# A change to a kernel

A Trainium2 kernel in Tile. Each change is traced through the code before it is run; then its result is given, and at the end why.

## The inputs

From the reference program:

~~~python
D_MODEL = 1024
BATCH = 1
SEQ = 256
DEPTH = 2
N_MIXERS = 2
N_A = (DEPTH + 1) // 2
N_B = DEPTH // 2
SSM_EXPAND = 2
D_INNER = SSM_EXPAND * D_MODEL
SSM_HEAD_DIM = 64
SSM_HEADS = D_INNER // SSM_HEAD_DIM
SSM_GROUPS = 8
SSM_HPG = SSM_HEADS // SSM_GROUPS
SSM_STATE = 128
CONV_K = 4
CONV_DIM = D_INNER + 2 * SSM_GROUPS * SSM_STATE
SSM_IN_DIM = D_INNER + CONV_DIM + SSM_HEADS
NORM_GROUP = D_INNER // SSM_GROUPS
CHUNK = 128
DT_MIN = 0.001
DT_MAX = 0.1
MLA_HEADS = 16
Q_LORA = 384
KV_LORA = 256
QK_NOPE = 64
QK_ROPE = 32
V_DIM = 64
QK_DIM = QK_NOPE + QK_ROPE
MLA_IN_DIM = Q_LORA + KV_LORA + QK_ROPE
ROPE_THETA = 10000.0
Q_BLOCK = 128
D_FF = 2816
EPS = 1e-6
DEPTH_2 = 1
CHUNK_2 = 64
MLSTM_HEADS = 4
MLSTM_HD = D_MODEL // MLSTM_HEADS
MLSTM_W = MLSTM_HEADS * MLSTM_HD
DIFF_HEADS = 8
DIFF_HD = D_MODEL // (2 * DIFF_HEADS)
DIFF_W = DIFF_HEADS * 2 * DIFF_HD
RET_HEADS = 4
RET_HD = D_MODEL // RET_HEADS
RET_W = RET_HEADS * RET_HD
N_IN = sum(IN_SIZES)
def setup_inputs(seed=0):
    out = dict(first_inputs(seed))
    for name, value in second_inputs(seed + 1).items():
        if name != "x":
            out[name + "_2"] = value
    return out
def setup_inputs(seed=0):
    import zlib
    import numpy as np
    out = dict(_drawn_inputs(seed))
    spreads = {}
    factors = {'mla_q_a_norm': 6.337,
     'mla_q_norm': 6.525,
     'mla_k_norm': 6.452,
     'diff_lambda_2': 5.429,
     'diff_subln_2': 2.903}
    for name, (base, spread) in spreads.items():
        noise = np.random.default_rng([zlib.crc32(name.encode()), seed]).standard_normal(out[name].shape)
        drawn = base * np.exp(spread * noise) if base else spread * noise
        out[name] = __import__('jax').numpy.asarray(drawn.astype(out[name].dtype))
    for name, factor in factors.items():
        out[name] = (out[name] * factor).astype(out[name].dtype)
    return out
~~~

## The kernel

This version passes the check below. Parts that the changes do not touch are left out, as marked.

~~~python
import math
from contextlib import ExitStack
import numpy as np
import concourse.bacc as _bacc
import concourse.bass as bass
import concourse.tile as tile
from concourse import mybir
from concourse.bass_utils import run_bass_kernel_spmd as _run
F32 = mybir.dt.float32
F32R = mybir.dt.float32r
I32 = mybir.dt.int32
AF = mybir.ActivationFunctionType
ALU = mybir.AluOpType
AX = mybir.AxisListType
P = 128
S = 256
NT = S // P
D = 1024
DFF = 2816
EPS = 1e-6
BIG = 1e30
SLOT = 1032
_INS = [
# ... lines 24 to 30 left out
_WEIGHTS = [
# ... lines 32 to 36 left out
    def __init__(self, total):
        self.buf = np.empty(total, np.float32)
        self.off = 0
    def add(self, a):
        kt, n = a.shape[0] // P, a.shape[1]
        o, sz = self.off, a.size
        self.buf[o:o + sz].reshape(P, kt, n)[...] = a.reshape(kt, P, n).transpose(1, 0, 2)
        self.off += sz
        return o
class Columns:
    def __init__(self, rows):
        self.rows, self.parts, self.n, self.at = rows, [], 0, {}
    def add(self, name, a):
        a = np.asarray(a, np.float32).reshape(self.rows, -1)
        self.parts.append(a)
        self.at[name] = (self.n, a.shape[1])
        self.n += a.shape[1]
    def array(self):
        return np.ascontiguousarray(np.concatenate(self.parts, axis=1))
def pcol(v):
    v = np.asarray(v)
    k = v.shape[-1] // P
    return np.moveaxis(v.reshape(v.shape[:-1] + (k, P)), -1, 0)
# ... lines 60 to 103 left out
class Kernel:
    def __init__(self, ctx, tc, I, A, W, cols):
        self.tc, self.nc, self.I, self.A, self.W = tc, tc.nc, I, A, W
        self.c, self.r, self.g, self.b = cols
        self.n = 0
        pool = lambda name, bufs=1, **kw: ctx.enter_context(tc.tile_pool(name=name, bufs=bufs, **kw))
# ... lines 110 to 120 left out
    def nm(self, s):
        self.n += 1
        return f"{s}{self.n}"
    def slot(self, dt=F32, tag="s"):
        return self.st.tile([P, SLOT], dt, tag=tag, name=self.nm("slot"))
    def work(self, shape=(P, 512), tag="w", dt=F32, bufs=None):
        kw = {"bufs": bufs or {"w": 8, "h": 6}[tag]}
        return self.wk.tile(list(shape), dt, tag=tag, name=self.nm(tag), **kw)
    def small(self, n, tag=None, bufs=4):
        return self.sm.tile([P, n], F32, tag=tag or f"sm{n}", name=self.nm("sm"), bufs=bufs)
    def pacc(self):
        return self.acc.tile([P, 512], F32, tag="acc", name=self.nm("acc"))
    def paux(self):
        return self.aux.tile([P, 512], F32, tag="aux", name=self.nm("aux"))
    def col(self, name):
        o, n = self.c.at[name]
        return self.ct[:, o:o + n]
    def row(self, name):
        o, n = self.r.at[name]
        return self.rt[:, o:o + n]
    def unit(self, a, pool=False):
# ... lines 142 to 145 left out
        raw = self.raw.tile([P, 2048], F32, tag="raw", name=self.nm("raw"))
        h = self.wh.tile([P, 2048], F32R, tag="wh", name=self.nm("wh"))
        l = self.wl.tile([P, 2048], F32R, tag="wl", name=self.nm("wl"))
# ... lines 149 to 158 left out
    def mm3(self, out, lhs, rhs, start, stop):
        (lh, ll), (rh, rl) = lhs, rhs
        mm = self.nc.tensor.matmul
        mm(out, lhsT=lh, rhs=rh, start=start, stop=False)
        mm(out, lhsT=lh, rhs=rl, start=False, stop=False)
        mm(out, lhsT=ll, rhs=rh, start=False, stop=stop)
    def mm(self, out, lhsT, rhs, start=True, stop=True):
        self.nc.tensor.matmul(out, lhsT=lhsT, rhs=rhs, start=start, stop=stop)
    def tr(self, out, in_):
        k = in_.shape[0]
        self.nc.tensor.transpose(out=out, in_=in_, identity=self.col("ident")[:k, :k])
    def split(self, h, l, src, scale=None):
        nc = self.nc
        if scale is None:
            nc.scalar.activation(out=h, in_=src, func=AF.Copy)
            nc.vector.tensor_tensor(out=l, in0=src, in1=h.bitcast(F32), op=ALU.subtract)
        else:
            nc.scalar.activation(out=h, in_=src, func=AF.Copy, scale=scale)
            nc.vector.scalar_tensor_tensor(out=l, in0=src, scalar=scale, in1=h.bitcast(F32),
                                           op0=ALU.mult, op1=ALU.subtract)
    def tokens(self, accs, aT, units, n, last=1):
        K = sum(kt for kt, _ in units)
# ... lines 181 to 191 left out
    def kunits(self, a, kmax=4, pool=False):
        K = a.shape[0] // P
        return [(min(kmax, K - k), (lambda k=k: self.unit(a[k * P:min(K, k + kmax) * P], pool)))
                for k in range(0, K, kmax)]
    def features(self, ps, xT, a):
        U = self.unit(a)
        nf = a.shape[1] // P
        for f in range(nf):
            for k in range(8):
                w = (U[0][:, k, f * P:(f + 1) * P], U[1][:, k, f * P:(f + 1) * P])
                self.mm3(ps[:, f * S:(f + 1) * S], w, xT(k, None), k == 0, k == 7)
# ... lines 203 to 217 left out
    def norm(self, x, gain, by_token=False):
        nc = self.nc
        ss = self.small(4, "ss")
        H = [self.xt.tile([P, 4, S], F32R, tag="xh", name=self.nm("xh")) for _ in range(2)]
        L = [self.xt.tile([P, 4, S], F32R, tag="xl", name=self.nm("xl")) for _ in range(2)]
# ... lines 223 to 240 left out
        def xT(k, t):
            sl = slice(0, S) if t is None else slice(t * P, (t + 1) * P)
            return H[k // 4][:, k % 4, sl], L[k // 4][:, k % 4, sl]
        return xT, [r[:, t:t + 1] for t in range(NT)]
    def rows_of(self, r):
        nc = self.nc
        ps = self.paux()
        for t in range(NT):
            dg = self.work((P, S), "h")[:, :P]
            nc.vector.tensor_scalar(out=dg, in0=self.col("ident"), scalar1=r[t], scalar2=None, op0=ALU.mult)
            self.mm(ps[:, t * P:(t + 1) * P], self.ones, dg)
        rb = self.xt.tile([P, S], F32, tag="rb", bufs=1, name=self.nm("rb"))
        nc.vector.tensor_copy(out=rb, in_=ps[:, :S])
        return rb
    def scale_rows(self, out, ps, rb, nf):
        self.nc.vector.tensor_tensor(out=out.rearrange("p (f n) -> p f n", f=nf),
                                     in0=ps.rearrange("p (f n) -> p f n", f=nf),
                                     in1=rb.unsqueeze(1).to_broadcast([P, nf, S]), op=ALU.mult)
# ... lines 259 to 274 left out
    def setup(self, w0):
        nc, A = self.nc, self.A
        self.x = [self.xp.tile([P, D], F32, name=f"x{t}") for t in range(NT)]
        self.ct = self.const.tile([P, self.c.n], F32, name="ct")
        self.rt = self.const.tile([P, self.r.n], F32, name="rt")
# ... lines 280 to 282 left out
        for hf in range(2):
            for t in range(NT):
                sl = slice(hf * 512, (hf + 1) * 512)
                nc.sync.dma_start(out=self.x[t][:, sl], in_=A["x"][t * P:(t + 1) * P, sl])
            first.append(self.unit(w0[hf * S:(hf + 1) * S, :]))
        self.mhalf = self.const.tile([P, 64], F32, name="mhalf")
        nc.vector.memset(self.mhalf, -0.5)
        self.ones = self.const.tile([P, P], F32, name="ones")
        nc.vector.memset(self.ones, 1.0)
        self.trg = self.const.tile([P, P], F32R, name="trg")
        return [(2, lambda u=u: u) for u in first]
    def more_constants(self):
        nc, A = self.nc, self.A
        n0 = self.c.at["tri_le"][0]
        nc.sync.dma_start(out=self.ct[:, n0:], in_=A["cols"][:, n0:])
        nc.sync.dma_start(out=self.rt, in_=A["rows"].to_broadcast([P, self.r.n]))
        self.posi = self.const.tile([P, NT], I32, name="posi")
        nc.sync.dma_start(out=self.posi, in_=A["pos"].rearrange("o (t p) -> p (o t)", p=P))
# ... lines 301 to 332 left out
        def aT(k, t):
            hv, lv = gT[k // 4]
            return hv[:, k % 4, t * P:(t + 1) * P], lv[:, k % 4, t * P:(t + 1) * P]
        self.out_proj(aT, wd, post)
    def out_proj(self, aT, w, post):
        for hf in range(2):
            ps = [self.pacc() for _ in range(NT)]
            self.tokens(ps, aT, self.kunits(w[:, hf * 512:(hf + 1) * 512]), 512, last=1 + hf)
            post(hf, ps)
    def add_scaled(self, s):
        def post(hf, ps):
            for t in range(NT):
                xs = self.x[t][:, hf * 512:(hf + 1) * 512]
                self.nc.vector.scalar_tensor_tensor(out=xs, in0=ps[t], scalar=s, in1=xs, op0=ALU.mult, op1=ALU.add)
        return post
    def mamba(self, gain, w_in, w_out, post):
# ... lines 349 to 351 left out
        def gate(g):
            pz = [self.pacc() for _ in range(NT)]
            self.tokens(pz, xT, self.kunits(w_in[:, g * S:g * S + 512]), 512)
            o = self.slot()[:, :2 * 512].rearrange("p (t n) -> p t n", t=2)
            for t in range(NT):
                nc.scalar.activation(out=o[:, t, :], in_=pz[t], func=AF.Silu, scale=r[t])
            return o
        sz = gate(0)
        ps = self.pacc()
# ... lines 361 to 363 left out
        ps = self.paux()
        for t in range(NT):
            self.tr(ps[:, t * 32:(t + 1) * 32], dtf[:, t * P:(t + 1) * P])
        keep = lambda n, nm: self.st.tile([P, n], F32, tag=nm, bufs=1, name=nm)
        dt, da = keep(64, "dt"), keep(64, "da")
        two = lambda a: a.rearrange("p (c h) -> p c h", c=2)
# ... lines 370 to 376 left out
        ps = self.paux()
# ... lines 378 to 385 left out
        def decay(g):
            dc = self.slot()
            for c in range(2):
                R = self.slot(F32R)[:, :1024]
# ... lines 390 to 431 left out
        for _ in prev:
            pass
        def aT(k, t):
            q = oT[k // 8]
            i, kk = (k % 8) // 4, k % 4
            sl = slice(kk * S + t * P, kk * S + (t + 1) * P)
            return q[i][:, sl], q[2 + i][:, sl]
        self.out_proj(aT, w_out, post)
    def conv(self, out, u, w, f, b=None):
        V = self.nc.vector
        wc = lambda j: self.col(w)[:, 4 * f + j:4 * f + j + 1]
        if b is None:
            V.tensor_scalar(out=out, in0=u, scalar1=wc(3), scalar2=None, op0=ALU.mult)
        else:
            self.nc.scalar.activation(out=out, in_=u, func=AF.Identity, scale=wc(3), bias=self.col(b)[:, f:f + 1])
        for j in (1, 2, 3):
            V.scalar_tensor_tensor(out=out[:, j:], in0=u[:, :S - j], scalar=wc(3 - j), in1=out[:, j:],
                                   op0=ALU.mult, op1=ALU.add)
    def ssd(self, g, xbc, decay, dt, ex, sz, oT):
        nc, V = self.nc, self.nc.vector
        B, C = xbc[:, 0:S], xbc[:, S:2 * S]
        X = [xbc[:, 2 * S:3 * S], xbc[:, 3 * S:4 * S]]
# ... lines 454 to 457 left out
        ps = self.paux()
        for c in range(2):
            sl = slice(c * P, (c + 1) * P)
            self.mm(ps[:, sl], B[:, sl], C[:, sl])
        self.tr(ps[:, S:S + P], B[:, :P])
# ... lines 463 to 486 left out
        py = self.paux()
        for c in range(2):
            for h in range(4):
                sl = slice(c * S + h * 64, c * S + (h + 1) * 64)
                self.mm(py[:, sl], decay[:, c * 512 + h * P:c * 512 + (h + 1) * P], xdt[:, sl])
        st = self.work((P, S), "h")
# ... lines 493 to 509 left out
        for c in range(2):
            sl = slice(c * S, (c + 1) * S)
            V.tensor_scalar(out=xd[:, sl], in0=xd[:, sl], scalar1=rr[:, c:c + 1], scalar2=None, op0=ALU.mult)
        pt = self.paux()
# ... lines 514 to 517 left out
        for f in range(2):
            k = (2 * g + f) % 8
            sl = slice((k % 4) * S, (k % 4 + 1) * S)
            self.split(oT[k // 4][:, sl], oT[2 + k // 4][:, sl], pt[:, f * S:(f + 1) * S],
                       scale=self.col("ssm_norm")[:, 2 * g + f:2 * g + f + 1])
    def rope_tables(self):
# ... lines 524 to 526 left out
        c = lambda nm: self.const.tile([P, n], F32, name=nm)
# ... lines 528 to 560 left out
    def rotate(self, out, x, g, heads):
        V = self.nc.vector
        tb = [a.unsqueeze(2).to_broadcast([P, NT, heads, 16]) for a in self.rope[g]]
        x1, x2 = x[:, :, :, :16], x[:, :, :, 16:]
        w = self.work((P, S), "h")[:, :NT * heads * 16].rearrange("p (t h f) -> p t h f", t=NT, h=heads)
        V.tensor_tensor(out=out[:, :, :, :16], in0=x1, in1=tb[0], op=ALU.mult)
        V.tensor_tensor(out=w, in0=x2, in1=tb[1], op=ALU.mult)
        V.tensor_tensor(out=out[:, :, :, :16], in0=out[:, :, :, :16], in1=w, op=ALU.subtract)
        w = self.work((P, S), "h")[:, :NT * heads * 16].rearrange("p (t h f) -> p t h f", t=NT, h=heads)
        V.tensor_tensor(out=out[:, :, :, 16:], in0=x2, in1=tb[2], op=ALU.mult)
        V.tensor_tensor(out=w, in0=x1, in1=tb[3], op=ALU.mult)
        V.tensor_tensor(out=out[:, :, :, 16:], in0=out[:, :, :, 16:], in1=w, op=ALU.add)
# ... lines 573 to 580 left out
        hv, lv = (a[:, :nk * S].rearrange("p (k n) -> p k n", k=nk) for a in (h, l))
        ss = self.small(2)
        for t in range(NT):
            junk = self.work(tag="w")
            nc.scalar.activation(out=junk[:, :n], in_=src[t], func=AF.Square, accum_out=ss[:, t:t + 1])
            ps = self.paux()
            for i in range(nk):
                self.tr(ps[:, i * P:(i + 1) * P], src[t][:, i * P:(i + 1) * P])
            tmp = self.work(tag="w")[:, :n].rearrange("p (k n) -> p k n", k=nk)
            nc.vector.tensor_tensor(out=tmp, in0=ps[:, :n].rearrange("p (k n) -> p k n", k=nk),
                                    in1=gain.unsqueeze(2).to_broadcast([P, nk, P]), op=ALU.mult)
            self.split(hv[:, :, t * P:(t + 1) * P], lv[:, :, t * P:(t + 1) * P], tmp)
        rr = self.small(2)
        self.rsq(rr, ss, n, ss)
        def aT(k, t):
            return hv[:, k, t * P:(t + 1) * P], lv[:, k, t * P:(t + 1) * P]
        return aT, [rr[:, t:t + 1] for t in range(NT)]
    def heads_T(self, src, gain):
        o = self.slot()
        for hp in range(2):
            ps = self.paux()
            for i in range(2):
                for t in range(NT):
                    self.tr(ps[:96, i * S + t * P:i * S + (t + 1) * P], src[:, t, 2 * hp + i, :])
            self.nc.scalar.activation(out=o[:96, hp * 512:(hp + 1) * 512], in_=ps[:96, :], func=AF.Copy,
                                      scale=self.col(gain)[:96, :])
        return o[:96, :1024].rearrange("p (h n) -> p h n", h=4)
    def mla(self, gain, w_in, w_q, w_kv, w_out, post):
        nc, V = self.nc, self.nc.vector
        xT, r = self.norm(self.x, gain)
        cq = {}
        for i, c0, n in ((1, 384, 288), (0, 0, 384)):
            ps = [self.pacc() for _ in range(NT)]
            self.tokens(ps, xT, self.kunits(w_in[:, c0:c0 + n]), n)
            o = [self.work(tag="w")[:, :n] for _ in range(NT)]
            for t in range(NT):
                nc.scalar.activation(out=o[t], in_=ps[t][:, :n], func=AF.Copy, scale=r[t])
            cq[i] = o
            if i == 1:
                kvT_in, rkv = self.lora([a[:, :256] for a in cq[1]], 256, self.col("kva"))
        qT_in, rq = self.lora(cq[0], 384, self.col("qa"))
        wkv = w_kv.reshape(256, 16, 128)
        wk, wv = wkv[:, :, :64].reshape(256, 1024), wkv[:, :, 64:].reshape(256, 1024)
        vt = [self.slot() for _ in range(NT)]
        oT = [self.slot(F32R) for _ in range(4)]
        kr = self.st.tile([P, NT, 1, 32], F32, tag="kr", bufs=1, name="kr")
        qs, ks, ka, q, k, pr = {}, {}, {}, {}, {}, {}
        def rope_k():
            ss = self.small(2)
            for t in range(NT):
                junk = self.work(tag="w")
                nc.scalar.activation(out=junk[:, :32], in_=cq[1][t][:, 256:], func=AF.Square, accum_out=ss[:, t:t + 1])
            rk = self.small(2)
            self.rsq(rk, ss, 32, ss)
            kn = self.work((P, S), "h")[:, :64].rearrange("p (t h f) -> p t h f", t=NT, h=1)
            for t in range(NT):
                V.tensor_scalar(out=kn[:, t, 0, :], in0=cq[1][t][:, 256:], scalar1=rk[:, t:t + 1], scalar2=None,
                                op0=ALU.mult)
            self.rotate(kr, kn, "kr", 1)
        def Av(i):
            ps = [self.pacc() for _ in range(NT)]
            self.tokens(ps, kvT_in, self.kunits(wv[:, i * 512:i * 512 + 512]), 512)
            for t in range(NT):
                nc.scalar.activation(out=vt[t][:, i * 512:i * 512 + 512], in_=ps[t], func=AF.Copy, scale=rkv[t])
        def Ak(i):
            ps = [self.pacc() for _ in range(NT)]
            self.tokens(ps, kvT_in, self.kunits(wk[:, i * 512:i * 512 + 512]), 512)
            o, sq = self.slot()[:, :1024], self.slot()[:, :1024]
            self.evac_sq(ps, o, sq, rkv, 512)
            m, rs = self.small(16), self.small(16)
            V.tensor_reduce(out=m, in_=sq.rearrange("p (g n) -> p g n", n=64), axis=AX.X, op=ALU.add)
            self.rsq(rs, m, 64, m)
            ks[i] = o, rs
        def Bk(i):
            o, rs = ks.pop(i)
            for hh in range(2):
                a = self.slot()[:, :768].rearrange("p (t h d) -> p t h d", t=NT, h=4)
                k4 = o.rearrange("p (t h d) -> p t h d", t=NT, h=8)[:, :, hh * 4:hh * 4 + 4, :]
                rb = rs.rearrange("p (t h) -> p t h", t=NT)[:, :, hh * 4:hh * 4 + 4].unsqueeze(3)
                V.tensor_tensor(out=a[:, :, :, :64], in0=k4, in1=rb.to_broadcast([P, NT, 4, 64]), op=ALU.mult)
                nc.gpsimd.tensor_copy(out=a[:, :, :, 64:], in_=kr.to_broadcast([P, NT, 4, 32]))
                ka[2 * i + hh] = a
        def Ck(hb):
            k[hb] = self.heads_T(ka.pop(hb), "kn")
        def Aq(hb):
            ps = [self.pacc() for _ in range(NT)]
            self.tokens(ps, qT_in, self.kunits(w_q[:, hb * 384:(hb + 1) * 384]), 384)
            o, sq = self.slot()[:, :768], self.slot()[:, :768]
            self.evac_sq(ps, o, sq, rq, 384)
            s3, m, rs = self.small(24), self.small(16), self.small(16)
            V.tensor_reduce(out=s3, in_=sq.rearrange("p (g n) -> p g n", n=32), axis=AX.X, op=ALU.add)
            s3v = s3.rearrange("p (g i) -> p g i", i=3)
            V.tensor_tensor(out=m[:, :8], in0=s3v[:, :, 0], in1=s3v[:, :, 1], op=ALU.add)
            V.tensor_scalar(out=m[:, :8], in0=m[:, :8], scalar1=0.5, scalar2=None, op0=ALU.mult)
            V.tensor_copy(out=m[:, 8:], in_=s3v[:, :, 2])
            self.rsq(rs, m, 32, m)
            qs[hb] = o, rs
        def Bq(hb):
            o, rs = qs[hb]
            q4 = o.rearrange("p (t h d) -> p t h d", t=NT, h=4)
            b = lambda a, n: a.rearrange("p (t h) -> p t h", t=NT).unsqueeze(3).to_broadcast([P, NT, 4, n])
            V.tensor_tensor(out=q4[:, :, :, :64], in0=q4[:, :, :, :64], in1=b(rs[:, :8], 64), op=ALU.mult)
            qr = self.work((P, S), "h").rearrange("p (t h d) -> p t h d", t=NT, h=4)
            V.tensor_tensor(out=qr, in0=q4[:, :, :, 64:], in1=b(rs[:, 8:], 32), op=ALU.mult)
            self.rotate(q4[:, :, :, 64:], qr, "qr", 4)
            qs[hb] = q4
        def Cq(hb):
            q[hb] = self.heads_T(qs.pop(hb), "qn")
        def S1(hb):
            pr[hb] = self.mla_scores(q.pop(hb), k.pop(hb))
        def S2(hb):
            pr[hb] = self.mla_probs(*pr[hb])
        def S3(hb):
            self.mla_pv(hb, pr.pop(hb), vt, oT)
        Ak(0), Av(0), rope_k(), Aq(0), Bk(0), Aq(1), Bq(0), Ck(0), Ak(1), Cq(0), Bq(1), Av(1), Ck(1), S1(0), Cq(1)
        Aq(2), Bk(1), S2(0), S1(1), Aq(3), Bq(2), S3(0), S2(1), Ck(2), Cq(2), Bq(3), S3(1), S1(2), Ck(3), Cq(3)
        aT = self.slots_T(oT)
        acc = [[self.pacc() for _ in range(NT)] for _ in range(2)]
        def out(k0):
            for hf in range(2):
                U = self.unit(w_out[k0 * P:(k0 + 4) * P, hf * 512:(hf + 1) * 512], pool=True)
                for t in range(NT):
                    for i in range(4):
                        self.mm3(acc[hf][t], aT(k0 + i, t), (U[0][:, i, :], U[1][:, i, :]), k0 + i == 0, k0 + i == 7)
        out(0), S2(2), S1(3), S3(2), S2(3), S3(3), out(4)
        for hf in range(2):
            post(hf, acc[hf])
    def evac_sq(self, ps, out, sq, rr, n):
        for t in range(NT):
            sl = slice(t * n, (t + 1) * n)
            self.nc.scalar.activation(out=sq[:, sl], in_=ps[t][:, :n], func=AF.Square, scale=rr[t])
            self.nc.vector.tensor_scalar(out=out[:, sl], in0=ps[t][:, :n], scalar1=rr[t], scalar2=None, op0=ALU.mult)
    def mla_scores(self, q, k):
        nc, V = self.nc, self.nc.vector
        scale = 96 ** -0.5
        mask = self.col("mla_mask")
        mn, sm = self.small(8, "mn"), self.small(8, "sum")
        p = [self.work(tag="w"), self.slot()]
        pv = [p[0].rearrange("p (h n) -> p h n", h=4), p[1][:, :1024].rearrange("p (h n) -> p h n", h=4)]
        for t in range(NT):
            ke = (t + 1) * P
            per = 512 // ke
            for h in range(4):
                if h % per == 0:
                    ps = self.paux()
                sc = ps[:, (h % per) * ke:(h % per + 1) * ke]
                self.mm(sc, q[:, h, t * P:(t + 1) * P], k[:, h, :ke])
                i = t * 4 + h
                V.tensor_tensor_reduce(out=pv[t][:, h, :], in0=sc, in1=mask[:, S - ke:], scale=-scale, scalar=3e38,
                                       op0=ALU.add, op1=ALU.min, accum_out=mn[:, i:i + 1])
                nc.scalar.activation(out=pv[t][:, h, :], in_=pv[t][:, h, :], func=AF.Exp, scale=-1.0,
                                     bias=mn[:, i:i + 1], accum_out=sm[:, i:i + 1])
        return pv, sm
    def mla_probs(self, pv, sm):
        nc, V = self.nc, self.nc.vector
        rs = self.small(8)
        V.reciprocal(out=rs, in_=sm)
        pT = {}
        for t in range(NT):
            for h in range(4):
                V.tensor_scalar(out=pv[t][:, h, :], in0=pv[t][:, h, :], scalar1=rs[:, t * 4 + h:t * 4 + h + 1],
                                scalar2=None, op0=ALU.mult)
            for kb in range(t + 1):
                ps = self.paux()
                for h in range(4):
                    self.tr(ps[:, h * P:(h + 1) * P], pv[t][:, h, kb * P:(kb + 1) * P])
                o = self.work(tag="w")
                nc.scalar.activation(out=o, in_=ps, func=AF.Copy)
                pT[t, kb] = o
        return pT
    def mla_pv(self, hb, pT, vt, oT):
        po = self.paux()
        for i in range(2):
            for t in range(NT):
                for kb in range(t + 1):
                    for hh in range(2):
                        h = 2 * i + hh
                        c = (4 * hb + h) * 64
                        self.mm(po[hh * 64:(hh + 1) * 64, i * S + t * P:i * S + (t + 1) * P], vt[kb][:, c:c + 64],
                                pT[t, kb][:, h * P:(h + 1) * P], kb == 0, kb == t)
        kk = 2 * hb
        sl = slice((kk % 4) * S, (kk % 4) * S + 512)
        self.split(oT[kk // 4][:, sl], oT[2 + kk // 4][:, sl], po)
    def gates(self, g8, hst):
        nc, V = self.nc, self.nc.vector
        lf, c = self.small(8, "lf"), self.small(8, "cc")
        t4 = lambda a: a.rearrange("p (t h) -> p t h", t=NT)
        for t in range(NT):
            V.tensor_scalar(out=lf[:, 4 * t:4 * t + 4], in0=g8[t][:, 4:], scalar1=-1.0, scalar2=None, op0=ALU.mult)
        self.softplus(lf, lf)
        V.tensor_scalar(out=lf, in0=lf, scalar1=-1.0, scalar2=None, op0=ALU.mult)
        ps = self.paux()
        self.mm(ps[:, 0:4], self.col("tri_le"), lf[:, 0:4])
        self.mm(ps[:, 4:8], self.ones, lf[:, 0:4], True, False)
        self.mm(ps[:, 4:8], self.col("tri_le"), lf[:, 4:8], False, True)
        b = self.small(8, "bb")
        V.tensor_copy(out=b, in_=ps[:, :8])
        for t in range(NT):
            V.tensor_tensor(out=c[:, 4 * t:4 * t + 4], in0=g8[t][:, :4], in1=b[:, 4 * t:4 * t + 4], op=ALU.subtract)
        ps = self.paux()
        for t in range(NT):
            self.tr(ps[:4, t * P:(t + 1) * P], c[:, 4 * t:4 * t + 4])
        cT = self.work((P, S), "h")
        V.tensor_copy(out=cT[:4, :], in_=ps[:4, :S])
        cm = self.work((P, S), "h")
        V.tensor_tensor_scan(out=cm[:4, :], data0=cT[:4, :], data1=cT[:4, :], initial=0.0, op0=ALU.max, op1=ALU.max)
        ps = self.paux()
        for t in range(NT):
            self.tr(ps[:, 4 * t:4 * t + 4], cm[:4, t * P:(t + 1) * P])
        guard = self.st.tile([P, 8], F32, tag="guard", bufs=1, name="guard")
        V.tensor_tensor(out=guard, in0=ps[:, :8], in1=b, op=ALU.add)
        nc.scalar.activation(out=guard, in_=guard, func=AF.Exp, scale=-1.0)
        Wt = []
        for hp in range(2):
            w = self.slot()[:, :768]
            ps = self.paux()
            for i in range(2):
                h = 2 * hp + i
                self.mm(ps[:, i * S:(i + 1) * S], self.col("ident")[:4, h:h + 1].to_broadcast([4, P]), cm[:4, :])
            for i in range(2):
                h = 2 * hp + i
                V.scalar_tensor_tensor(out=w[:, i * 384:i * 384 + S], in0=ps[:, i * S:(i + 1) * S],
                                       scalar=c[:, h:h + 1], in1=self.col("big_gt"), op0=ALU.subtract, op1=ALU.max)
                V.scalar_tensor_tensor(out=w[:, i * 384 + S:(i + 1) * 384], in0=ps[:, i * S + P:(i + 1) * S],
                                       scalar=c[:, 4 + h:5 + h], in1=self.col("big_gt")[:, :P],
                                       op0=ALU.subtract, op1=ALU.max)
            nc.scalar.activation(out=w, in_=w, func=AF.Exp, scale=-1.0)
            Wt += [w[:, :384], w[:, 384:]]
        return Wt, guard
    def qk_scores(self, b):
        q, k = [b[:, :S], b[:, S:2 * S]], [b[:, 2 * S:3 * S], b[:, 3 * S:4 * S]]
        ps = self.paux()
        for d in range(2):
            self.mm(ps[:, :S], k[d][:, :P], q[d], d == 0, d == 1)
        for d in range(2):
            self.mm(ps[:, S:S + P], k[d][:, P:], q[d][:, P:], d == 0, d == 1)
        return ps[:, :384]
    def head_out(self, o, h, oT):
        ps = self.paux()
        for f in range(2):
            for t in range(NT):
                self.tr(ps[:, f * S + t * P:f * S + (t + 1) * P], o[:, t * S + f * P:t * S + (f + 1) * P])
        kk = 2 * h
        sl = slice((kk % 4) * S, (kk % 4) * S + 512)
        self.split(oT[kk // 4][:, sl], oT[2 + kk // 4][:, sl], ps)
    def slots_T(self, oT):
        def aT(k, t):
            sl = slice((k % 4) * S + t * P, (k % 4) * S + (t + 1) * P)
            return oT[k // 4][:, sl], oT[2 + k // 4][:, sl]
        return aT
    def tok_block(self, xT, w):
        ps = [self.pacc() for _ in range(NT)]
        self.tokens(ps, xT, self.kunits(w), w.shape[1])
        return ps
    def qk_pair(self, xT, rb, w, out, conv=None):
        ps = self.pacc()
        self.features(ps, xT, w)
        if conv is None:
            self.scale_rows(out, ps, rb, 2)
            return
        u, v = self.work(tag="w"), self.work(tag="w")
        self.scale_rows(u, ps, rb, 2)
        for i in range(2):
            self.conv(v[:, i * S:(i + 1) * S], u[:, i * S:(i + 1) * S], "mconv", conv + i)
        self.nc.scalar.activation(out=out, in_=v, func=AF.Silu)
    def block2(self, gain, w, w_m, w_d, w_r, w_out, post):
        nc, V = self.nc, self.nc.vector
        off, o = {}, 0
        for nme, sz in zip(("mq", "mk", "mv", "mo", "mi", "mf", "dq", "dk", "dv", "rq", "rk", "rv", "rg", "gates"),
                           (D, D, D, D, 4, 4, D, D, D, D, D, D, D, 3 * D)):
            off[nme], o = o, o + sz
        cols = lambda nme, a, n: w[:, off[nme] + a:off[nme] + a + n]
        xT, r = self.norm(self.x, gain)
        rb = self.rows_of(r)
        r2 = self.small(2, "r2")
        rh = []
        for t in range(NT):
            V.tensor_scalar(out=r2[:, t:t + 1], in0=r[t], scalar1=0.5, scalar2=None, op0=ALU.mult)
            rh.append(r2[:, t:t + 1])
        va = [self.slot().rearrange("p (h n) -> p h n", h=4) for _ in range(NT)]
        for t in range(NT):
            V.memset(va[t][:, :, 256:257], 1.0)
        wmv = np.concatenate([cols("mi", 0, 8), cols("mv", 0, D)], 1)
        g8 = []
        for i in range(3):
            ps = self.tok_block(xT, wmv[:, 344 * i:344 * i + 344])
            for t in range(NT):
                if i == 0:
                    g = self.small(8, "g8")
                    V.scalar_tensor_tensor(out=g, in0=ps[t][:, :8], scalar=r[t], in1=self.row("gate_bias"),
                                           op0=ALU.mult, op1=ALU.add)
                    g8.append(g)
# ... lines 873 to 884 left out
        def pairs(n, q, k, conv=False):
            def f0():
                qk[n] = self.slot()
                self.qk_pair(xT, rb, q, qk[n][:, :512], 2 * n[1] if conv else None)
            def f1():
                self.qk_pair(xT, rb, k, qk[n][:, 512:1024], 8 + 2 * n[1] if conv else None)
            return [f0, f1]
        def tok(n, w, func, scale, then=None):
            def f():
                ps = self.tok_block(xT, w)
                tk[n] = self.slot()
                for t in range(NT):
                    nc.scalar.activation(out=tk[n][:, t * 512:(t + 1) * 512], in_=ps[t], func=func, scale=scale[t])
                if then is not None:
                    then(tk[n])
            return f
        def sig(a):
            V.tensor_scalar(out=a[:, :1024], in0=a[:, :1024], scalar1=0.5, scalar2=0.5, op0=ALU.mult, op1=ALU.add)
        def mlstm(h, oT):
            sc = self.qk_scores(qk.pop(("m", h)))
            pm = self.work(tag="w")
            V.scalar_tensor_tensor(out=pm[:, :384], in0=sc, scalar=1.0 / 16, in1=Wt[h], op0=ALU.mult, op1=ALU.mult)
            yield
            num = [self.paux() for _ in range(NT)]
# ... lines 909 to 930 left out
            yield
            self.head_out(hm, h, oT)
        def ret(h, oT):
            sc = self.qk_scores(qk.pop(("r", h)))
            pm = self.work(tag="w")
            V.tensor_tensor(out=pm[:, :384], in0=sc, in1=mk[h // 2][:, (h % 2) * 384:(h % 2 + 1) * 384], op=ALU.mult)
            yield
            ps = self.paux()
            vr = tk["rv", h // 2]
            vh = [vr[:, t * 512 + (h % 2) * S:t * 512 + (h % 2 + 1) * S] for t in range(NT)]
            self.mm(ps[:, :S], pm[:, :P], vh[0])
            self.mm(ps[:, S:], pm[:, P:S], vh[0], True, False)
            self.mm(ps[:, S:], pm[:, S:S + P], vh[1], False, True)
            ss, rr = self.small(2), self.small(2)
            for t in range(NT):
                junk = self.work((P, S), "h")
                nc.scalar.activation(out=junk, in_=ps[:, t * S:(t + 1) * S], func=AF.Square, accum_out=ss[:, t:t + 1])
            self.rsq(rr, ss, S, ss)
            hr = self.work(tag="w")
            sg = tk["rg", h // 2]
            for t in range(NT):
                V.scalar_tensor_tensor(out=hr[:, t * S:(t + 1) * S], in0=ps[:, t * S:(t + 1) * S], scalar=rr[:, t:t + 1],
                                       in1=sg[:, t * 512 + (h % 2) * S:t * 512 + (h % 2 + 1) * S],
                                       op0=ALU.mult, op1=ALU.mult)
            yield
            self.head_out(hr, h, oT)
        def diff(hp, oT):
            b = qk.pop(("d", hp))
            vd, bias = tk["dv", hp // 2], db[hp // 2]
            st = []
            for i in range(2):
                h = 2 * hp + i
                st.append(self.diff_scores(b[:, i * S:(i + 1) * S], b[:, 512 + i * S:512 + (i + 1) * S],
                                           bias[:, (h % 4) * S:(h % 4 + 1) * S]))
                if i == 0:
                    yield
            st[0] = self.diff_probs(*st[0], lamt)
            yield
            st[1] = self.diff_probs(*st[1], lamt)
            vh = lambda i: [vd[:, t * 512 + ((2 * hp + i) % 4) * P:t * 512 + ((2 * hp + i) % 4 + 1) * P] for t in range(NT)]
            st[0] = self.diff_pv(st[0], vh(0))
            yield
            st[1] = self.diff_pv(st[1], vh(1))
            yield
            pd = self.paux()
            for i in range(2):
                for t in range(NT):
                    self.tr(pd[:, i * S + t * P:i * S + (t + 1) * P], st[i][:, t * P:(t + 1) * P])
            kk = 2 * hp
            sl = slice((kk % 4) * S, (kk % 4) * S + 512)
            self.split(oT[kk // 4][:, sl], oT[2 + kk // 4][:, sl], pd, scale=self.subln)
        mk = [self.slot() for _ in range(2)]
        o0 = self.b.at["ret"][0]
        for i in range(2):
            nc.gpsimd.dma_start(out=mk[i][:, :768], in_=self.A["cols2"][:, o0 + 768 * i:o0 + 768 * i + 768])
        db = {}
        o1 = self.b.at["diff"][0]
        def bias(i):
            def f():
                db[i] = self.slot()
                nc.gpsimd.dma_start(out=db[i][:, :1024], in_=self.A["cols2"][:, o1 + 1024 * i:o1 + 1024 * i + 1024])
            return f
        new = lambda: [self.slot(F32R) for _ in range(4)]
        oM = new()
        oR, oD = [], []
        lamt = self.lam()
        items = []
        for h in range(4):
            f = pairs(("m", h), cols("mq", 256 * h, 256), cols("mk", 256 * h, 256), True)
            if h % 2 == 0:
                f.append(tok(("mo", h // 2), cols("mo", 256 * h, 512), AF.Tanh, rh, sig))
            items.append((f, lambda h=h: mlstm(h, oM)))
        for h in range(4):
            f = pairs(("r", h), cols("rq", 256 * h, 256), cols("rk", 256 * h, 256))
            if h % 2 == 0:
                f.append(tok(("rv", h // 2), cols("rv", 256 * h, 512), AF.Copy, r))
                f.append(tok(("rg", h // 2), cols("rg", 256 * h, 512), AF.Silu, r))
            if h == 0:
                f.append(lambda: oR.extend(new()))
            items.append((f, lambda h=h: ret(h, oR)))
        mrg = lambda wg, a, ww, first: [(lambda hf=hf: self.merge(xT, rh, cols("gates", wg, D), self.slots_T(a), ww, y,
                                                                  first, hf)) for hf in range(2)]
        for hp in range(4):
            f = pairs(("d", hp), cols("dq", 256 * hp, 256), cols("dk", 256 * hp, 256))
            if hp % 2 == 0:
                f.append(tok(("dv", hp // 2), cols("dv", 256 * hp, 512), AF.Copy, r))
                f.append(bias(hp // 2))
            if hp == 0:
                f = mrg(0, oM, w_m, True) + f
                f.append(lambda: oD.extend(new()))
            items.append((f, lambda hp=hp: diff(hp, oD)))
        last = mrg(2 * D, oR, w_r, False)
        for f in items[0][0]:
            f()
        prev = iter(())
        for i, (_, mkgen) in enumerate(items):
            fills = items[i + 1][0] if i + 1 < len(items) else last
            cur = mkgen()
            fi = iter(fills)
            n = 0
            while True:
                live = [next(prev, 0), next(cur, 0)] if n else [next(cur, 0)]
                n += 1
                f = next(fi, None)
                if f is not None:
                    f()
                if f is None or n >= 3:
                    break
            for f in fi:
                next(cur, 0), f()
            for _ in prev:
                pass
            prev = cur
        for _ in prev:
            pass
        for f in mrg(D, oD, w_d, False):
            f()
        H = [self.xt.tile([P, 4, S], F32R, tag="xh", name=self.nm("xh")) for _ in range(2)]
        L = [self.xt.tile([P, 4, S], F32R, tag="xl", name=self.nm("xl")) for _ in range(2)]
        for hf in range(2):
            for t in range(NT):
                ps = self.paux()
                for i in range(4):
                    self.tr(ps[:, i * P:(i + 1) * P], y[t][:, hf * 512 + i * P:hf * 512 + (i + 1) * P])
                self.split(H[hf][:, :, t * P:(t + 1) * P], L[hf][:, :, t * P:(t + 1) * P],
                           ps.rearrange("p (k n) -> p k n", k=4), scale=0.5)
        yT = lambda k, t: (H[k // 4][:, k % 4, t * P:(t + 1) * P], L[k // 4][:, k % 4, t * P:(t + 1) * P])
        self.out_proj(yT, w_out, post)
    def lam(self):
        nc, V = self.nc, self.nc.vector
        lm, l2 = self.row("lam"), self.small(4, "lam")
        for i in range(2):
            j = self.work((P, S), "h")
            V.tensor_tensor_reduce(out=j[:, :64], in0=lm[:, 128 * i:128 * i + 64], in1=lm[:, 128 * i + 64:128 * i + 128],
                                   scale=1.0, scalar=0.0, op0=ALU.mult, op1=ALU.add, accum_out=l2[:, i:i + 1])
        nc.scalar.activation(out=l2[:, :2], in_=l2[:, :2], func=AF.Exp)
        V.tensor_tensor(out=l2[:, 2:3], in0=l2[:, 0:1], in1=l2[:, 1:2], op=ALU.subtract)
        V.tensor_scalar(out=l2[:, 2:3], in0=l2[:, 2:3], scalar1=0.8 - 0.6, scalar2=None, op0=ALU.add)
        V.tensor_scalar(out=l2[:, 3:4], in0=self.col("subln"), scalar1=1.0 - (0.8 - 0.6), scalar2=None, op0=ALU.mult)
        self.subln = l2[:, 3:4]
        return l2[:, 2:3]
    def diff_scores(self, q, k, bias):
        nc, V = self.nc, self.nc.vector
        mn, sm = self.small(4, "dmn"), self.small(4, "dsm")
        p = [self.work((P, S), "h"), self.work(tag="w")]
        for t in range(NT):
            ke = (t + 1) * P
            ps = self.paux()
            for c in range(2):
                sl = slice(c * 64, (c + 1) * 64)
                sc, pc, i = ps[:, c * ke:(c + 1) * ke], p[t][:, c * ke:(c + 1) * ke], 2 * t + c
                self.mm(sc, q[sl, t * P:(t + 1) * P], k[sl, :ke])
                V.tensor_tensor_reduce(out=pc, in0=sc, in1=bias[:, S - ke:], scale=-0.125, scalar=3e38,
                                       op0=ALU.add, op1=ALU.min, accum_out=mn[:, i:i + 1])
                nc.scalar.activation(out=pc, in_=pc, func=AF.Exp, scale=-1.0, bias=mn[:, i:i + 1],
                                     accum_out=sm[:, i:i + 1])
        return p, sm
    def diff_probs(self, p, sm, lam):
        nc, V = self.nc, self.nc.vector
        rs = self.small(4, "drs")
        V.reciprocal(out=rs, in_=sm)
        ps = self.paux()
        for t in range(NT):
            ke = (t + 1) * P
            p1, p2 = p[t][:, :ke], p[t][:, ke:2 * ke]
            V.tensor_scalar(out=p2, in0=p2, scalar1=rs[:, 2 * t + 1:2 * t + 2], scalar2=lam, op0=ALU.mult, op1=ALU.mult)
            V.scalar_tensor_tensor(out=p1, in0=p1, scalar=rs[:, 2 * t:2 * t + 1], in1=p2, op0=ALU.mult, op1=ALU.subtract)
            for kb in range(t + 1):
                self.tr(ps[:, (t + kb) * P:(t + kb + 1) * P], p1[:, kb * P:(kb + 1) * P])
        aT = self.work(tag="w")
        nc.scalar.activation(out=aT[:, :384], in_=ps[:, :384], func=AF.Copy)
        return aT
    def diff_pv(self, aT, v):
        nc, V = self.nc, self.nc.vector
        po = self.paux()
        self.mm(po[:, :P], aT[:, :P], v[0])
        self.mm(po[:, P:S], aT[:, P:S], v[0], True, False)
        self.mm(po[:, P:S], aT[:, S:S + P], v[1], False, True)
        ss, rr = self.small(2), self.small(2)
        for t in range(NT):
            junk = self.work((P, S), "h")
            nc.scalar.activation(out=junk[:, :P], in_=po[:, t * P:(t + 1) * P], func=AF.Square, accum_out=ss[:, t:t + 1])
        self.rsq(rr, ss, P, ss)
        od = self.work((P, S), "h")
        for t in range(NT):
            V.tensor_scalar(out=od[:, t * P:(t + 1) * P], in0=po[:, t * P:(t + 1) * P], scalar1=rr[:, t:t + 1],
                            scalar2=None, op0=ALU.mult)
        return od
    def merge(self, xT, rh, wg, aT, w, y, first, hf):
        nc, V = self.nc, self.nc.vector
        sl = slice(hf * 512, (hf + 1) * 512)
        pg = self.tok_block(xT, wg[:, sl])
        th = [self.work(tag="w") for _ in range(NT)]
        for t in range(NT):
            nc.scalar.activation(out=th[t], in_=pg[t], func=AF.Tanh, scale=rh[t])
        po = self.tok_block(aT, w[:, sl])
        for t in range(NT):
            out = y[t][:, sl] if first else th[t]
            V.scalar_tensor_tensor(out=out, in0=th[t], scalar=1.0, in1=po[t], op0=ALU.add, op1=ALU.mult)
            if not first:
                nc.gpsimd.tensor_tensor(out=y[t][:, sl], in0=y[t][:, sl], in1=th[t], op=ALU.add)
    def add_normed(self, gname, out=False):
        nc, V = self.nc, self.nc.vector
        keep = {}
        def post(hf, ps):
            if hf == 0:
                o0 = self.g.at[gname][0]
                keep["g"] = self.slot()[:, :D]
                nc.gpsimd.dma_start(out=keep["g"], in_=self.A["rows2"][:, o0:o0 + D].to_broadcast([P, D]))
                keep["ss"] = self.small(4, "ss")
                keep["pg"] = [self.slot()[:, :D] for _ in range(NT)]
            g, ss, pg = keep["g"], keep["ss"], keep["pg"]
            sl = slice(hf * 512, (hf + 1) * 512)
            for t in range(NT):
                junk = self.work(tag="w")
                nc.scalar.activation(out=junk, in_=ps[t], func=AF.Square, accum_out=ss[:, 2 * t + hf:2 * t + hf + 1])
                V.scalar_tensor_tensor(out=pg[t][:, sl], in0=ps[t], scalar=32.0, in1=g[:, sl], op0=ALU.mult, op1=ALU.mult)
                if hf == 0:
                    continue
                s1, rr = self.small(1, "s1"), self.small(1, "s1")
                V.tensor_scalar(out=s1, in0=ss[:, 2 * t:2 * t + 1], scalar1=ss[:, 2 * t + 1:2 * t + 2], scalar2=D * EPS,
                                op0=ALU.add, op1=ALU.add)
                nc.gpsimd.tensor_tensor(out=rr, in0=s1, in1=self.mhalf[:, :1], op=ALU.pow)
                for h in range(2):
                    s2 = slice(h * 512, (h + 1) * 512)
                    xs = self.x[t][:, s2]
                    V.scalar_tensor_tensor(out=xs, in0=pg[t][:, s2], scalar=rr, in1=xs, op0=ALU.mult, op1=ALU.add)
                    if out:
                        nc.sync.dma_start(out=self.A["out"][t * P:(t + 1) * P, s2], in_=xs)
        return post
    def run(self, upto):
        I = self.I
        first = self.setup(I["ffn_w_gate"][0, 0, :512, :512])
        o, n = self.c.at["gains"]
        G = lambda i: self.ct[:, o + 8 * i:o + 8 * i + 8]
        o2 = self.c.at["gains2"][0]
        G2 = lambda i: self.ct[:, o2 + 8 * i:o2 + 8 * i + 8]
        half = self.add_scaled(0.5)
        F = lambda i, j: (I["ffn_w_gate"][i, j], I["ffn_w_up"][i, j], I["ffn_w_down"][i, j], half)
        stages = [
            lambda: (self.ffn(G(0), *F(0, 0), first=first), self.rope_tables()),
            lambda: self.mamba(G(1), I["ssm_w_in"][0], I["ssm_w_out"][0], self.add_scaled(1.0)),
            lambda: self.ffn(G(2), *F(0, 1)),
            lambda: self.ffn(G(3), *F(1, 0)),
            lambda: self.mla(G(4), I["mla_w_in"][0], I["mla_w_q_b"][0], I["mla_w_kv_b"][0], I["mla_w_out"][0],
                             self.add_scaled(1.0)),
            lambda: self.ffn(G(5), *F(1, 1)),
            lambda: self.block2(G2(0), I["w_in_2"][0], I["w_mlstm_out_2"][0], I["w_diff_out_2"][0],
                                I["w_ret_out_2"][0], I["w_out_2"][0], self.add_normed("g1")),
            lambda: self.ffn(G2(2), I["w_ffn_in_2"][0][:, :DFF], I["w_ffn_in_2"][0][:, DFF:], I["w_ffn_out_2"][0],
                             self.add_normed("g3", True), by_token=True),
        ]
        for s in stages[:upto]:
            s()
        if upto < len(stages):
            for t in range(NT):
                self.nc.sync.dma_start(out=self.A["out"][t * P:(t + 1) * P, :], in_=self.x[t])
def build(inputs, upto=99):
    I = {k: np.asarray(inputs[k]) for k in _INS}
    cols = constants(I)
    total = sum(I[k].size for k in _WEIGHTS) + 96 * D
    W = Weights(total)
    arrays = {"cols": cols[0].array(), "rows": cols[1].array(), "rows2": cols[2].array(),
              "cols2": cols[3].array(), "x": np.ascontiguousarray(I["x"].reshape(S, D)),
              "pos": np.ascontiguousarray(I["positions"]).astype(np.int32, copy=False)}
    nc = _bacc.Bacc("TRN2", target_bir_lowering=False, num_devices=1)
    A = {k: nc.dram_tensor(k, a.shape, mybir.dt.from_np(a.dtype), kind="ExternalInput").ap()
         for k, a in arrays.items()}
    A["w"] = nc.dram_tensor("w", (total,), F32, kind="ExternalInput").ap()
    A["out"] = nc.dram_tensor("out", (S, D), F32, kind="ExternalOutput").ap()
    with tile.TileContext(nc) as tc, ExitStack() as ctx:
        k = Kernel(ctx, tc, I, A, W, cols)
        k.run(upto)
    arrays["w"] = W.buf
    return nc, arrays, W.off == total
def kernel(**inputs):
    nc, arrays, full = build(inputs)
    assert full
    r = _run(nc, [arrays], core_ids=[0])
    return r.results[0]["out"].reshape(1, S, D)
~~~

## The check

Each version is built for the chip and then run in the instruction-level simulator with its race detector on. The run must end, and the outputs must be finite and agree with the reference within bounds. A version can fail by a data race, a semaphore race, a deadlock, NaN or inf, wrong values, a read of memory that it has not written, or a refusal by the build. The simulator fills memory that was never written with NaN and refuses most reads of bytes that still belong to an earlier tile. Tile gives a tile its slot at its first write; tiles of one tag take their slots in the order in which the code first writes them, while other ready work may be reordered; a deadlock over slots is found when the kernel is built.

## Change 1, to the kernel above

~~~diff
--- before.py
+++ after.py
@@ -723,8 +723,9 @@
             for h in range(4):
                 if h % per == 0:
                     ps = self.paux()
+                    for i in range(per):
+                        self.mm(ps[:, i * ke:(i + 1) * ke], q[:, h + i, t * P:(t + 1) * P], k[:, h + i, :ke])
                 sc = ps[:, (h % per) * ke:(h % per + 1) * ke]
-                self.mm(sc, q[:, h, t * P:(t + 1) * P], k[:, h, :ke])
                 i = t * 4 + h
                 V.tensor_tensor_reduce(out=pv[t][:, h, :], in0=sc, in1=mask[:, S - ke:], scale=-scale, scalar=3e38,
                                        op0=ALU.add, op1=ALU.min, accum_out=mn[:, i:i + 1])
@@ -1078,8 +1079,9 @@
             ps = self.paux()
             for c in range(2):
                 sl = slice(c * 64, (c + 1) * 64)
+                self.mm(ps[:, c * ke:(c + 1) * ke], q[sl, t * P:(t + 1) * P], k[sl, :ke])
+            for c in range(2):
                 sc, pc, i = ps[:, c * ke:(c + 1) * ke], p[t][:, c * ke:(c + 1) * ke], 2 * t + c
-                self.mm(sc, q[sl, t * P:(t + 1) * P], k[sl, :ke])
                 V.tensor_tensor_reduce(out=pc, in0=sc, in1=bias[:, S - ke:], scale=-0.125, scalar=3e38,
                                        op0=ALU.add, op1=ALU.min, accum_out=mn[:, i:i + 1])
                 nc.scalar.activation(out=pc, in_=pc, func=AF.Exp, scale=-1.0, bias=mn[:, i:i + 1],
~~~

### Trace

1. The hunks.
- Hunk 1, `mla_scores`: the score matmuls of all heads sharing one `paux` tile are issued right after `ps = self.paux()`. The per-head `self.mm(sc, ...)` is removed. It touches PSUM tag "aux", `q`, `k`, and reuses the name `i`.
- Hunk 2, `diff_scores`: the `c` loop is split, so both matmuls come before both reduce/Exp pairs. It touches tag "aux", `q[sl]` and `k[sl]` with `sl` at partitions 0:64 and 64:128.

2. Hunk 1 indices.
- t=0: ke=128, per=4, and only h=0 allocates. i=0..3 write columns 0:128, 128:256, 256:384, 384:512 from heads 0..3. `sc` for h reads `(h%4)*128`, which matches.
- t=1: ke=256, per=2. h=0 writes heads 0 and 1 at 0:256 and 256:512. h=2 takes a new tile and writes heads 2 and 3. h=3 reads columns 256:512, which hold head 3.
- The largest `h + i` is 3, inside the four heads of `heads_T`. Each tile is 512 fp32, one 2 KiB bank.

3. Does the reused `i` corrupt the `mn` and `sm` columns? `i = t * 4 + h` is assigned after the inner loop and before the reduce, so the columns still run 0..7.

4. Do several `start=True` matmuls in one bank damage each other? Each is a complete group (`start=True, stop=True` by default). The Trainium skill, "PSUM — Partial Sum Buffer", states that a first matmul clears written-bits over the bank, not data. Nothing accumulates afterwards, so the earlier columns stay readable with their values. This holds for both hunks.

5. Neighbours on TensorE in hunk 1. `heads_T` returns `o[:96, :1024]`, so every `lhsT` and `rhs` starts at partition 0 with K=96. All the back-to-back matmuls use the same row position, and matmuls complete in program order. The vector reads of `sc` follow all writes to the bank, through Tile's dependency on `ps`. Hunk 1 holds no unordered pair.

6. Hunk 2 indices. At t=0, c=0 writes columns 0:128 and c=1 writes 128:256. At t=1 they write 0:256 and 256:512. The second loop does not use `sl`, and `sc`, `pc`, `i = 2*t + c` are unchanged. The addressed data is the same as before.

7. Row positions in hunk 2. `q` and `k` are `b[:, i*S:(i+1)*S]` and `b[:, 512+i*S:...]` of a 128-partition slot. c=0 contracts partitions 0:64 and c=1 contracts partitions 64:128. The Trainium skill, "TensorE: Matmul & The Clock Gate", says the row tile follows the operands' start partition and that matmuls in distinct row groups run concurrently, a few nanoseconds apart. These are row tiles at 0 and 64. Both outputs cover partitions 0:128 of the same `ps`, so they share one bank in all four quadrants.

8. What separated the two before? The old order was matmul c=0, then `V.tensor_tensor_reduce(... in0=sc ...)` reading the bank, then matmul c=1. Tile serializes same-bank accesses of two engines within a tensor. The reduce waited for matmul c=0, and matmul c=1 waited for the reduce. That chain through VectorE kept the two row tiles apart.

9. What separates them now? The loop issues `self.mm(ps[:, c * ke:(c + 1) * ke], q[sl, ...], k[sl, :ke])` twice with no other access to `ps` in between. The column ranges are disjoint, so no data dependency exists, and two TensorE instructions under Tile get queue order only. Queue order fixes the start and end order but allows overlap in time. The Trainium skill, "PSUM — Partial Sum Buffer", states that different row tiles may not access the same bank at once, that software must synchronise them, and that such writes raised the collision error at 4 or more fp32 columns. Here the widths are 128 and 256. The pair is a bank conflict that nothing orders, first met at hp=0, head 0, t=0.

10. Do similar lines in the passing code contradict this? `mla_pv` writes `po[hh*64:(hh+1)*64, ...]`, which are column tiles on disjoint quadrants with K=128, and those are allowed. They are a different case from row tiles.

11. Slots and space. The count and order of `paux`, `work` and `small` allocations are unchanged, and what the hoist adds ahead of a tile's readers is only that tile's matmuls, so no slot cycle arises. The pool sizes sit in the omitted `__init__` lines and do not bear on this. Operands keep their engines and memories.

12. Weighing. Hunk 1 is sound. Hunk 2 removes the VectorE read that ordered two row-tile matmuls into one bank, and the unordered pair exists on every schedule. Whether the build or the race detector reports it first is not shown in the printed lines. The fault itself is a PSUM bank conflict, so the forecast is a data race in `diff_scores`.

Verdict before the run: it fails with a data race (chance of passing: 17 in 100).

### Result

The version failed with a data race.

~~~text
PsumBankConflict: PSUM bank conflict (core 0): PE WRITE(aux1799_11649) and the earlier PE WRITE(aux1799_11649) both use PSUM bank 7, partitions 0-31, and nothing orders them: the earlier instruction is PE instruction #7182 and engine PE is only synchronized with PE instructions through #7133. PSUM collision: two Tensor Engine matmuls from different row tiles (stationary operands at SBUF partitions 0 and 64, tiling mode 64x128) write the same PSUM bank quadrant (partitions 0-127 and 0-127) without ordering. The PE array runs different row tiles of one tiling mode concurrently; on trn2 this is NRT error 1004 (PSUM_COLLISION) at 4 or more fp32 columns per matmul and silently wrong sums at 1-2 columns.
Prior Instruction I-11650 :  PE Matmult wait:S[DVE_49]>=1335 out=[dt.float32@aux1799_11649_set:[[512, 128], [1, 128]]] in=[dt.float32@slot1772_11453_set+512:[[1032, 64], [1, 128]], dt.float32@slot1772_11453_set:[[1032, 64], [1, 128]]] start_tensor_calc=True stop_tensor_calc=True tile_size=(64, 128) tile_position=(0, 0) 
Current Instruction I-11651 :  PE Matmult out=[dt.float32@aux1799_11649_set+128:[[512, 128], [1, 128]]] in=[dt.float32@slot1772_11453_set+66560:[[1032, 64], [1, 128]], dt.float32@slot1772_11453_set+66048:[[1032, 64], [1, 128]]] start_tensor_calc=True stop_tensor_calc=True tile_size=(64, 128) tile_position=(64, 0)  update:S[PE_49]+=2
~~~

## Trying a fix

Steps 7 to 9 found this fault. I-11650 at tile_position (0, 0) and I-11651 at (64, 0) are the `c` = 0 and `c` = 1 matmuls of `diff_scores`, both into `aux1799_11649`, bank 7. Each row tile needs its own PSUM tile, leaving both matmuls ahead of the reduces.

~~~diff
--- before.py
+++ after.py
@@ -1077,10 +1077,10 @@
         for t in range(NT):
             ke = (t + 1) * P
-            ps = self.paux()
+            ps = [self.paux() for _ in range(2)]
             for c in range(2):
                 sl = slice(c * 64, (c + 1) * 64)
-                self.mm(ps[:, c * ke:(c + 1) * ke], q[sl, t * P:(t + 1) * P], k[sl, :ke])
+                self.mm(ps[c][:, :ke], q[sl, t * P:(t + 1) * P], k[sl, :ke])
             for c in range(2):
-                sc, pc, i = ps[:, c * ke:(c + 1) * ke], p[t][:, c * ke:(c + 1) * ke], 2 * t + c
+                sc, pc, i = ps[c][:, :ke], p[t][:, c * ke:(c + 1) * ke], 2 * t + c
                 V.tensor_tensor_reduce(out=pc, in0=sc, in1=bias[:, S - ke:], scale=-0.125, scalar=3e38,
                                        op0=ALU.add, op1=ALU.min, accum_out=mn[:, i:i + 1])
~~~

Two live tiles never share a bank, and a reused slot waits for the reduce that read its old tile, so the two row tiles no longer meet. Each `diff_scores` call now takes four `aux` tiles instead of two. Each needs only one matmul and one reduce before release, so no slot cycle is visible, and `mlstm` already holds two such tiles. The pool size is left out, and a later hidden fault remains the small risk. Chance of passing: 93 in 100.

The patched version passed the check.

The run confirms that the pair in `diff_scores` no longer meets in one bank; the patched version was not run on a chip. The patch cures the fault with separate PSUM tiles and adds no wait between the two matmuls. It keeps both hunks and takes four `aux` tiles a call instead of two, from the same pool. The left-out pool size proved sufficient. The `mla_scores` hunk passed with the rest, not tested alone.

## Why change 1 failed

The rule: two matmuls from different row tiles of one tiling mode must not write one PSUM bank quadrant unordered. It comes from the message and from the PSUM page cited in step 9. In the kernel before the change, the `V.tensor_tensor_reduce(... in0=sc ...)` between the two matmuls read the bank, so the second waited, through VectorE, for the first. By the message and that page the fault is real on a chip too (not run on a chip).

The trace in hindsight. Steps 7 to 9 decided it and hold. The message does not name `hp`, so the hp=0 of step 9 is likely only. The doubt in step 12 is settled: the failure came as a PSUM bank conflict between two PE writes. The patched version keeps the `mla_scores` hunk and passed, consistent with steps 2 to 5. Step 11 set aside the pool sizes in the left-out `__init__`; step 8 rested on Tile's same-bank ordering, not on a printed wait.

To carry over. When matmuls are hoisted so that they run back to back into one PSUM tile, compare the start partitions of their operands. If these put them in different row tiles and the outputs share a bank quadrant, check whether the moved read was the only ordering between the two.
